# A change to a kernel

A Trainium2 kernel in raw Bass. Each change is traced through the code before it is run; then its result is given, and at the end why.

## The inputs

From the reference program:

~~~python
D_MODEL = 2048
BATCH = 1
SEQ = 256
DEPTH = 1
CHUNK = 64
Q_BLOCK = 128
SSM_WIDTH = 1024
SSM_GROUP = 16
SSM_GROUPS = SSM_WIDTH // SSM_GROUP
SSM_STATE = 64
ATTN_WIDTH = 1024
N_HEADS = 8
HEAD_DIM = ATTN_WIDTH // N_HEADS // 2
V_DIM = 2 * HEAD_DIM
IN_WIDTH = SSM_WIDTH + 3 * ATTN_WIDTH + 2 * D_MODEL
_FF_RAW = -(-8 * D_MODEL // 3)
D_FF = -(-_FF_RAW // 256) * 256
N_BUCKETS = 32
MAX_DISTANCE = 128
RMS_EPS = 1e-6
SUBLN_EPS = 1e-5
DEPTH_2 = 2
CONV_DIM = 512
CONV_K = 3
MLA_HEADS = 8
QK_NOPE = 128
QK_ROPE = 64
QK_HEAD = QK_NOPE + QK_ROPE
V_DIM_2 = 128
MLA_DIM = MLA_HEADS * V_DIM_2
Q_LORA = 512
KV_LORA = 256
ROPE_THETA = 10000.0
RWKV_HEADS = 8
RWKV_N = 64
RWKV_DIM = RWKV_HEADS * RWKV_N
DECAY_LORA = 64
A_LORA = 64
RWKV_SHIFT_SIZES = (RWKV_DIM, DECAY_LORA, RWKV_DIM, RWKV_DIM, A_LORA)
RWKV_SHIFT_DIM = 3 * RWKV_DIM + DECAY_LORA + A_LORA
RWKV_GN_EPS = 64e-5
MIX_DIM = CONV_DIM + MLA_DIM + RWKV_DIM
IN_TOTAL = sum(IN_SIZES)
LN_EPS = 1e-5
def setup_inputs(seed=0):
    out = dict(first_inputs(seed))
    for name, value in second_inputs(seed + 1).items():
        if name != "x":
            out[name + "_2"] = value
    return out
def setup_inputs(seed=0):
    import zlib
    import numpy as np
    out = dict(_drawn_inputs(seed))
    spreads = {}
    factors = {'norm1_w': 2.839,
     'lam_re': 64.0,
     'lam_im': 33.704,
     'log_step': 23.081,
     'ssm_b_re': 45.528,
     'ssm_b_im': 45.331,
     'ssm_c_re': 47.096,
     'ssm_c_im': 47.136,
     'b_glu': 8.0,
     'q_norm_w': 5.386,
     'k_norm_w': 5.582,
     'lambda_k1': 2.677,
     'lambda_k2': 4.225,
     'subln_w': 5.797,
     'norm2_w': 3.679,
     'q_norm_g_2': 8.0,
     'kv_norm_g_2': 8.0,
     'rwkv_w0_2': 3.111,
     'rwkv_w2_2': 5.172,
     'rwkv_k_k_2': 64.0,
     'rwkv_k_a_2': 5.894,
     'rwkv_gn_g_2': 46.576,
     'rwkv_gn_b_2': 48.081}
    for name, (base, spread) in spreads.items():
        noise = np.random.default_rng([zlib.crc32(name.encode()), seed]).standard_normal(out[name].shape)
        drawn = base * np.exp(spread * noise) if base else spread * noise
        out[name] = __import__('jax').numpy.asarray(drawn.astype(out[name].dtype))
    for name, factor in factors.items():
        out[name] = (out[name] * factor).astype(out[name].dtype)
    return out
~~~

## The kernel

This version passes the check below. Parts that the changes do not touch are left out, as marked.

~~~python
from contextlib import ExitStack
import numpy as np
import concourse.bass as bass
from concourse import mybir
F32 = mybir.dt.float32
F32R = mybir.dt.float32r
I32 = mybir.dt.int32
ALU = mybir.AluOpType
ACT = mybir.ActivationFunctionType
AXX = mybir.AxisListType.X
MUL, ADD, SUB, MAX = ALU.mult, ALU.add, ALU.subtract, ALU.max
T = 256
# ... lines 13 to 25 left out
MATS = ["ident", "flip", "bd", "ones", "si", "eye", "lv01", "lv23", "lv45", "zero", "causal", "rot"]
COLS = ["eps6", "eps5", "epsg", "halfpi", "sgn", "nsgn", "par0", "par1", "half0", "half1", "freq"]
# ... lines 28 to 30 left out
def constants():
    s, t = np.meshgrid(np.arange(128), np.arange(128), indexing="ij")
    row, low = s % 64, t % 64
    m = {
        "ident": s == t, "flip": s + t == 127, "bd": s // 64 == t // 64, "ones": s >= 0,
# ... lines 36 to 53 left out
class Marks:
    def __init__(self, sem, *names):
        self.sem, self.per, self.made_so_far = sem, len(names), 0
        self.at = {n: i + 1 for i, n in enumerate(names)}
    def __call__(self, name, turn=0):
        return self.sem, self.per * turn + self.at[name]
    def made(self, name, turn=0):
        self.made_so_far += 1
        assert self.made_so_far == self.per * turn + self.at[name], (name, turn)
        return self.sem
# ... lines 64 to 94 left out
def v3(a, n):
    return a.rearrange("p (a b) -> p a b", a=n)
# ... lines 97 to 103 left out
def program(nc, A, out, ctx):
    def sem(name):
        return ctx.enter_context(nc.semaphore(name))
    def marks(name, *names):
        return Marks(sem(name), *names)
# ... lines 109 to 112 left out
    B = [banks[:, 512 * i:512 * i + 512] for i in range(8)]
# ... lines 114 to 118 left out
    at = [0]
# ... lines 120 to 127 left out
    def alloc(name, n):
        return place(name, n)[:, :]
    class Pair:
        def __init__(self, name, n):
            self.both = v3(place(name + "_hl", 2 * n, F32R)[:, :], 2)
# ... lines 133 to 139 left out
        def lo_f(self, a, b):
            return self.l[:, a:b].bitcast(F32)
        def tile(self, k):
            return self.hi(256 * k, 256 * k + 256), self.lo(256 * k, 256 * k + 256)
        def tiles(self, k):
            return self.both[:, :, 256 * k:256 * k + 256]
    cst = alloc("cst", NCONST)
    M = {k: cst[:, 128 * i:128 * i + 128] for i, k in enumerate(MATS[:4])}
    M.update({k: cst[:, NFIRST + 128 * i:NFIRST + 128 * i + 128] for i, k in enumerate(MATS[4:])})
    iota, reset = cst[:, 512:512 + T], cst[:, 512 + T:512 + 3 * T]
    K = {k: cst[:, 512 + 3 * T + i:512 + 3 * T + i + 1] for i, k in enumerate(COLS)}
    ident, eye, halves = M["ident"], M["eye"][:, 0:64], cst[:, 512 + 3 * T + COLS.index("half0"):512 + 3 * T + COLS.index("half0") + 2]
    two_blocks = NFIRST + 128 * (MATS.index("zero") - 4)
    MASK = cst[:, two_blocks:two_blocks + 256]
    LV = [M[f"lv{n // 2 * 2}{n // 2 * 2 + 1}"][:, 64 * (n % 2):64 * (n % 2) + 64] for n in range(6)]
# ... lines 155 to 160 stand in the diff
    PARTS_AT = at[0]
    wp = [Pair(f"wp{i}", 1024) for i in range(PARTS)]
    sqr = [alloc(f"sqr{i}", 512) for i in range(2)]
    rsd = alloc("rsd", 256)
    lamc = alloc("lamc", 8)
    dg, ss, bns, mv, rs = rsd, alloc("ss", 8), alloc("bns", 48), alloc("mv", 8), alloc("rs", 8)
    PHASE = like_the_parts()
    at[0] = (ARENA - 384) // 8 * 8
    prow = [alloc("prow0", 128), alloc("prow1", 128)]
    first_row = alloc("first_row", 128)
    PC, rows_, nrow = {"norm1": 0}, [], 16
    def param(key, pieces):
        nonlocal nrow
        n = pieces[0][0]
        if nrow // 128 != (nrow + n - 1) // 128:
# ... lines 176 to 196 left out
    for k, n, vec in (("w0", 4, A["rwkv_w0_2"]), ("a0", 4, A["rwkv_a0_2"]), ("kk", 4, A["rwkv_k_k_2"]),
# ... lines 198 to 200 left out
                      ("kvg", 2, A["kv_norm_g_2"]), ("lng", 16, A["ln_g_2"]), ("lnb", 16, A["ln_b_2"])):
# ... lines 202 to 204 left out
    at[0] = PHASE
    sgsA, vM, uT = v3(alloc("sgsA", 2048), 8), v3(alloc("vM", 2048), 2), v3(alloc("uT", 2048), 8)
# ... lines 207 to 215 left out
    X1, X2 = v3(alloc("X1", 1024), 8), v3(alloc("X2", 1024), 8)
    BP = [alloc("BP0", 1024), alloc("BP1", 1024)]
    BT = [alloc(f"BT{i}", 256) for i in range(2)]
    CT = [v3(alloc(f"CT{i}", 384), 3) for i in range(2)]
# ... lines 220 to 222 left out
    tb, tbl, lamv, lt = alloc("tb", 32), alloc("tbl", 384), v3(alloc("lamv", 256), 4), alloc("lt", 128)
    at[0] = UNITS
# ... lines 225 to 227 left out
    at[0] = SCR
    sga, sgsB = v3(alloc("sga", 4096), 16), v3(alloc("sgsB", 2048), 8)
    AFTER = at[0]
    aT = v3(alloc("aT", 2048), 8)
    Hb = v3(alloc("Hb", 2048), 8)
    nrm = [(alloc(f"nsq{i}", 512), alloc(f"nsd{i}", 512)) for i in range(2)]
    DE = [(alloc(f"dE0{i}", 384), alloc(f"dE1{i}", 384), alloc(f"dpT{i}", 384), alloc(f"dst{i}", 16)) for i in range(2)]
    at[0] = QK
    YP = Pair("YP", 2048)
    at[0] = AFTER
# ... lines 238 to 241 left out
    at[0] = PHASE
    FF = Pair("FF", 44 * T)
    gt = [alloc(f"gt{i}", 512) for i in range(4)]
    at[0] = (ARENA - 1024) // 8 * 8
    ang, nn, cosT, sinT = alloc("ang", T), alloc("nn", T), alloc("cosT", T), alloc("sinT", T)
    at[0] = (ARENA - 1024) // 8 * 8
    csq = alloc("csq", 2 * T)
    at[0] = PHASE
    mixT = v3(flat(xt), 16)
    LAYER = at[0]
    w2a2 = alloc("w2a2", 512)
    rx, kx, vx = v3(alloc("rx", 1024), 4), v3(alloc("kx", 1024), 4), v3(alloc("vx", 1024), 4)
    rg, wa, kpe = v3(alloc("rg", 1024), 4), alloc("wa", T), alloc("kpe", T)
    ckv, cq = v3(alloc("ckv", 512), 2), v3(alloc("cq", 1024), 4)
    mg, cu = v3(alloc("mg", 2048), 8), v3(alloc("cu", 1024), 4)
# ... lines 257 to 270 left out
        b["XX"] = b["SA"].rearrange("p (q k s) -> p q k s", q=2, k=2)
        b["X"], b["XT"] = b["XX"][:, :, 0, :], b["XX"][:, :, 1, :]
        b["AU"] = [pair(rx, c), pair(kx, c)]
        b["FT"], b["ST"], b["yo"], b["v"] = b["t0"], b["kk"], b["kb"], b["a"]
        RB.append(b)
    at[0] = LAYER
    MXr, MXc = Pair("MXr", 1024), Pair("MXc", 1024)
    at[0] = LOCAL
    qn, kn = v3(alloc("qn", 2048), 8), v3(alloc("kn", 2048), 8)
    vM2 = v3(alloc("vM2", 2048), 2)
    qp = v3(alloc("qp", 1024), 4)
    rtmp, kp2 = alloc("rtmp", 512), alloc("kp2", T)
    ME = [(alloc(f"mP{i}", 384), alloc(f"mpT{i}", 384), alloc(f"mst{i}", 8)) for i in range(2)]
    OWN = like_the_parts()
    CQ, CK = Pair("CQ", 1024), Pair("CK", 512)
    at[0] = OWN
# ... lines 287 to 292 stand in the diff
    def cols(name, n, W, c0, KT, home, **kw):
        for c in range(n):
            add(f"{name}{c}", W, [(c0 + 512 * c, 512)], KT, home, **kw)
    w1 = A["w_in"][0]
    cols("u", 2, w1, 0, 16, "AV")
    cols("q", 2, w1, 1024, 16, "AA", tokens=True)
    cols("k", 2, w1, 2048, 16, "AA", tokens=True)
    cols("v", 2, w1, 3072, 16, "AV", tokens=True)
    cols("gs", 4, w1, 4096, 16, "AA", tokens=True)
    cols("ga", 4, w1, 6144, 16, "AA", tokens=True)
    cols("glu", 2, A["w_glu"][0], 0, 8, "AA")
    cols("pa", 4, A["w_proj_attn"][0], 0, 8, "VV", tokens=True)
    cols("ps", 4, A["w_proj_ssm"][0], 0, 8, "VV", tokens=True)
    cols("wo", 4, A["w_out"][0], 0, 16, "VV", tokens=True)
    for c in range(11):
# ... lines 308 to 329 left out
    for i, j in enumerate(jobs):
        j.banks = (0, 1) if i % 2 == 0 else (2, 3)
        for m in range(0, j.KT, 2):
            k, p = (j.first + m) % j.KT, len(PIECE)
            filled[p % RAW] += 16 * len(j.pieces)
            PIECE.append((j, k, filled[p % RAW], m + 2 == j.KT))
            STEP += [(j, k, p, 0, m == 0), (j, k + 1, p, 1, False)]
        OF[j.name], ENDS[j.name], j.over = j, len(STEP), len(PIECE)
        j.freed = []
        for h in j.home:
            na, nv = na + (h == "A"), nv + (h == "V")
            j.freed.append((h, na if h == "A" else nv))
        NA[j.name], NV[j.name] = na, nv
    NP = len(PIECE)
    s_raw = [sem(f"s_raw{i}") for i in range(RAW)]
    s_ones, s_cst, s_pos, s_n1, s_par = sem("s_ones"), sem("s_cst"), sem("s_pos"), sem("s_n1"), sem("s_par")
    s_x = [sem("s_x0"), sem("s_x1")]
# ... lines 347 to 352 stand in the diff
    EV = {"A": s_evA, "V": s_evV}
    def freed(j, i):
        h, n = OF[j].freed[i]
        return EV[h], n
    def emptied(e, name):
        e.wait_ge(s_evA, NA[name])
        e.wait_ge(s_evV, NV[name])
    def over(name):
        return s_mm, OF[name].over
    XQ, XS, XA, XD = marks("x_sq", "q"), marks("x_sum", "s"), marks("x_root", "s"), marks("x_diag", "r", "d")
# ... lines 363 to 368 stand in the diff
    SSP, SLT, SA = marks("ssm_p", "x"), marks("ssm_t", "lam"), marks("ssm_a", "dt", "mag", "fa", "cs")
    SV = marks("ssm_v", "li", "th", "tmp", "n1", "n2", "f1", "f2", "f3", "f4", "f5", "t2", "den", "rd", "nr", "u2",
               "fr0", "v2", "fi0", "fi", "re2", "re", "im2", "im", "bp")
    BPJ, CPJ, WTR = marks("bproj", "b"), marks("cproj", "c"), marks("wtr", "t")
    TA, WT, GEL = marks("turn_a", "p", "w", "co"), marks("wt", "w"), marks("gelu", "g")
    TU, ROT, YV = marks("turn_v", "fr", "st"), marks("rot", "z", "zi"), marks("ssm_y", "y")
    SCN = marks("scan", "s", "si", "co")
    DP, DA, DB, DN = marks("tbl", "t"), marks("dn_sq", "q"), marks("dn_t", "t"), marks("dn_v", "n")
    DQ, DR, DC = marks("dn_root", "s"), marks("dn_rec", "r"), marks("dn_c", "c")
    def qk_block(m):
        x = qT if m < 4 else kT
        return x[:, 512 * (m % 4):512 * (m % 4) + 512]
    DL, DLA = marks("lam_v", "l1", "l2", "l3", "lam", "hb"), marks("lam_a", "e")
    SC, EXP, TR, PT, OVP = marks("sc", "m0", "m1"), marks("exp", "e0", "e1"), marks("ptr", "t"), marks("pT", "p"), marks("pv", "o")
    DS = marks("soft", "mx0", "mx1", "rc0", "rc1", "lm", "e1", "p")
    OE, OSD, OQ, ONP, ONV = marks("o_a", "o"), marks("o_sd", "s"), marks("o_sq", "q"), marks("o_t", "n"), marks("o_v", "r", "o")
    HALF, HLF = ("xo30", "xo31"), marks("half", "h")
    YSA, YSV, ASA, ASV = marks("y_hi", "h"), marks("y_lo", "l"), marks("a_hi", "h"), marks("a_lo", "l")
    GV, GA, YSL = marks("glu_v", "g"), marks("glu_hi", "h"), marks("glu_lo", "l")
    GSP, MTN, MSA, MSV = marks("m_p", "a"), marks("m_turn", "t"), marks("m_hi", "h"), marks("m_lo", "l")
    FTN, FSA, FSV = marks("f_turn", "t"), marks("f_hi", "h"), marks("f_lo", "l")
    ROV, ROA = marks("ang_v", "c", "f", "n1", "n2", "c1", "c2", "c3", "s", "m"), marks("ang_a", "sin", "abs", "cos")
    MV, MA = marks("misc_v", "w1", "w2"), marks("misc_a", "t")
    SH, CH, CG = marks("shift", "a", "b", "c", "d"), marks("conv", "a", "b", "c"), marks("cgate", "g")
    BXA, BXV, RXA, RXV = marks("c_hi", "h"), marks("c_lo", "l"), marks("r_hi", "h"), marks("r_lo", "l")
    CQA, CQP = marks("c_sq", "q0", "q1", "k0"), marks("c_sum", "q", "k")
    RPE, RV_, RPO = marks("rope_t", "r"), marks("rope_v", "a", "d"), marks("rope_p", "c")
    MSC, MEX, MTR, MPT, MOV = marks("msc", "s"), marks("mexp", "e"), marks("mtr", "t"), marks("mpT", "p"), marks("mpv", "o")
    MX, MS = marks("msoft_x", "mx"), marks("msoft", "rc", "p")
    MOE, MXA, MXV = marks("mo_v", "o"), marks("mo_hi", "h"), marks("mo_lo", "l")
    RT = [marks(f"rw_t{c}", "l1", "l2", "kk", "kr", "rk", "vt", "pb0", "pb1", "ta", "tb", "pk0", "pk1", "tk", "L0", "q",
                "p1", "xx1", "xt1", "p2", "xx2", "xt2", "p3", "xx3", "xt3", "p4", "xx4", "xt4", "p5", "xt5",
                "au0", "au1", "rf0", "rf1", "s0", "s1", "s2", "y0", "y1", "mean", "var", "vr") for c in range(2)]
    RV = [marks(f"rw_v{c}", "cum", "sg", "t1", "mx", "rt", "kp0", "kp", "kk", "kb", "rr", "bti", "bh", "rk", "bon",
                "pb0", "pb1", "la", "pk0", "pk1", "x0", "q", "xs", "xt1", "xt2", "xt3", "xt4", "xt5",
                "au1", "rp0", "ft0", "rp1", "ft1", "s0", "s1", "s2", "yc", "rv", "g1", "g2", "out") for c in range(2)]
    RA = [marks(f"rw_a{c}", "sg", "a", "n", "em", "ec", "ew", "ei", "vt", "ta", "tb", "tk", "p1", "p2", "p3", "p4", "p5",
                "au0", "y0", "y1", "sd") for c in range(2)]
    RG = [marks(f"rw_p{c}", "kk0", "t0", "at", "kti", "kh", "xt0", "m1", "m2", "m3", "m4", "m5", "ft", "v") for c in range(2)]
# ... lines 408 to 422 left out
    def _(e):
# ... lines 424 to 440 left out
        for i, name in enumerate(("lam_re", "lam_im")):
            e.dma_start(lam[i][0:32, :], A[name][0].rearrange("(n q) p -> n (q p)", q=2)).then_inc(s_s5, 16)
        e.dma_start(step, A["log_step"][0].partition_broadcast(128)).then_inc(s_s5, 16)
        for d, name in ((br, "ssm_b_re"), (bi, "ssm_b_im")):
            src = A[name][0].rearrange("(n q) p c -> q p n c", q=2)
            for q in range(2):
                e.dma_start(d[64 * q:64 * q + 64, :].rearrange("p (n c) -> p n c", n=32), src[q]).then_inc(s_s5, 16)
        cv = lambda n: A[n][0].rearrange("g c p -> (g c) p").rearrange("(i q) p -> q i p", q=128)
        for p in range(4, NP):
            if p == 6:
                for d, name in ((X1, "ssm_c_re"), (X2, "ssm_c_im")):
                    for q in range(2):
                        e.dma_start(d[:, :, 64 * q:64 * q + 64], cv(name)).then_inc(s_c5, 16)
            elif p == 8:
                e.dma_start(posi[:, :], A["positions_2"][0].partition_broadcast(128)).then_inc(s_pos, 16)
                e.dma_start(cst[:, NFIRST:NCONST], A["consts"][:, NFIRST:NCONST]).then_inc(s_cst, 16)
            for l, name in enumerate(("fd3", "xo30")):
                if p == OF[name].over + 8:
                    e.wait_ge(*over(name))
# ... lines 460 to 467 stand in the diff
    @blk.tensor
    def _(e):
        at, taken = Pace(ENDS), {}
        def bank(b, s, value):
            if b in taken:
                e.wait_ge(*taken[b])
            taken[b] = (s, value)
        def mm(o, lhsT, rhs, start, stop):
            return e.matmul(o, lhsT, rhs, start=start, stop=stop, skip_group_check=True)
        def operand(j, k):
            n, l = j.name[:-1], j.name[-1]
            if j.name == "u0" and k % 2 == 0:
                e.wait_ge(*NL("l", k // 2))
            elif j.name == "fg0" and k % 2 == 0:
                e.wait_ge(*NL("l", 8 + k // 2))
# ... lines 483 to 522 left out
        def step(t):
            j, k, p, i, first = STEP[t]
            end, w = t + 1 == ENDS[j.name], wp[p % PARTS]
            if first:
                for m, b in enumerate(j.banks):
# ... lines 528 to 564 left out
        def turned_x(stage, g):
# ... lines 566 to 573 left out
            for k in range(2):
                for t in range(2):
# ... lines 576 to 578 left out
                    else:
                        last = e.transpose(B[b][:, o:o + 128], src, ident)
            last.then_inc(XTR.made("t", n), 1)
        def turned_f(c):
            e.wait_ge(*freed(f"fu{c}", 1))
            for i in range(2):
                b, m = 4 + (2 * c + i) % 4, 2 * c + i
                bank(b, *FSV("l", m))
                for k in range(2):
                    for t in range(2):
                        o = 256 * i + 128 * k
                        last = e.transpose(B[b][:, 256 * k + 128 * t:256 * k + 128 * t + 128], gt[2 * (c % 2) + t][:, o:o + 128], ident)
                last.then_inc(FTN.made("t", m), 1)
        def turned_m(c):
            e.wait_ge(*GSP("a", 2 * c + 1))
            for i in range(2):
                b, m = 4 + (2 * c + i) % 4, 2 * c + i
                bank(b, *MSV("l", m))
                for k in range(2):
                    for t in range(2):
                        o = 256 * i + 128 * k
                        last = e.transpose(B[b][:, 256 * k + 128 * t:256 * k + 128 * t + 128], pair(sgs(c), t)[:, o:o + 128], ident)
# ... lines 601 to 611 left out
        e.transpose(B[5][:, 0:16], first_row[0:16, :], ident[0:16, 0:16]).then_inc(PCP.made("c1"), 1)
# ... lines 613 to 616 left out
        e.transpose(B[5][:, 0:128], prow[0], ident)
        e.transpose(B[5][:, 128:256], prow[1], ident).then_inc(PCP.made("c2"), 1)
# ... lines 619 to 621 left out
        e.transpose(B[5][:, 0:32], lam[0][0:32, :], ident[0:32, 0:32])
        e.transpose(B[5][:, 32:64], lam[1][0:32, :], ident[0:32, 0:32]).then_inc(SLT.made("lam"), 1)
# ... lines 624 to 626 left out
        def s_weights(i):
# ... lines 628 to 630 left out
            e.transpose(B[7][:, 0:128], BP[0][:, 128 * i:128 * i + 128], ident)
            e.transpose(B[7][:, 128:256], BP[1][:, 128 * i:128 * i + 128], ident)
            e.transpose(B[7][:, 256:384], X1[:, i, :], ident)
            e.transpose(B[7][:, 384:512], X2[:, i, :], ident).then_inc(WTR.made("t", i), 1)
        def s_result(i):
            bank(6, *YV("y", i))
            e.wait_ge(*SCN("co", 2 * i + 1))
            for m, (w, x, part) in enumerate(((0, 0, 0), (1, 0, 1), (2, 1, 1), (1, 1, 0))):
# ... lines 639 to 643 left out
        for t in range(16):
            i, r = t // 2, 2 * (t % 2)
            if t == 0:
                emptied(e, "u1")
# ... lines 648 to 665 left out
        for m in range(8):
# ... lines 667 to 669 left out
            for i in range(4):
                tr = e.transpose(B[b][:, 128 * i:128 * i + 128], qk_block(m)[:, 128 * i:128 * i + 128], ident)
            tr.then_inc(DB.made("t", m), 1)
            main(at.share(1.75))
        def d_scores(c, u):
# ... lines 675 to 680 left out
            for m, rw in enumerate(rows):
                mm(B[4 + m][:, 0:128], qh[rw, 0, h, :], kh[rw, 0, h, :], True, False)
            for m, rw in enumerate(rows):
                mm(B[4 + m][:, 128:384], qh[rw, 1, h, :], kh[rw, :, h, :], False, True).then_inc(SC.made(f"m{m}", k), 1)
        def turned(b, P, s, release):
            bank(b, *release)
            for i in range(3):
                tr = e.transpose(B[b][:, 128 * i:128 * i + 128], P[:, 128 * i:128 * i + 128], ident)
# ... lines 689 to 692 left out
        for what, u in DIFF_TURNS:
            for c in range(2):
# ... lines 695 to 700 left out
                elif what[0] == "O":
# ... lines 702 to 704 left out
                    emptied(e, "v1")
# ... lines 706 to 739 left out
        def r_stage(l, c, i):
# ... lines 741 to 746 left out
            def blocks(z, left, right):
                for m in range(8):
                    w = slice(64 * m, 64 * m + 64)
                    for h in half:
                        r_ = right[h, w] if right is not None else ident[h, h]
# ... lines 752 to 765 left out
            def by_channel(z, x):
                for n in range(4):
                    for q in range(2):
                        last = mm(B[z][half[q], 128 * n:128 * n + 128], x[:, 2 * n + q:2 * n + q + 1].broadcast_to([128, 64]),
                                  ident, n == 0, n == 3)
                return last
            def turned(z, tile):
                for n in range(4):
                    tr = e.transpose(B[z][:, 128 * n:128 * n + 128], tile(n), ident)
# ... lines 775 to 815 left out
            elif i == 5:
                bank(a, *A_("ta", l))
                for n in range(4):
                    for q in range(2):
                        for h in range(2):
                            last = mm(B[a][half[h ^ q], 128 * n + 64 * q:128 * n + 64 * q + 64], AR[:, 2 * n + h, 0:64], ident[:, half[q]],
# ... lines 822 to 834 left out
            elif i == 8:
# ... lines 836 to 841 left out
                for h in range(2):
                    last = mm(B[b][half[1 - h], 256:512], ident[half[h], half[h]], X["LA"][half[h], 256:512], False, True)
                last.then_inc(P_.made("q", l), 1)
            elif 9 <= i < 19 and i % 2:
# ... lines 846 to 849 left out
                crossing(0, v3(X["LB"] if lev % 2 else X["LA"], 2), X["X"], True).then_inc(P_.made(f"p{lev}", l), 1)
            elif 9 <= i < 19:
# ... lines 852 to 856 left out
                if lev < 5:
                    crossing(0, X["XT"], v3(X["P"], 2), False).then_inc(P_.made(f"xx{lev}", l), 1)
                    main(at.share(1))
                    e.wait_ge(*P_(f"xx{lev}", l))
                for q in range(2):
                    for n in range(4):
                        w, o = slice(64 * n, 64 * n + 64), 256 + 64 * n
                        for h in half:
                            last = mm(B[a + q][h, o:o + 64], v3(X["P"], 2)[h, q, w], X["XT"][h, q, w], n == 0, n == 3)
# ... lines 866 to 940 left out
        for l in range(2):
# ... lines 942 to 957 left out
            emptied(e, f"pq{l}")
# ... lines 959 to 964 left out
            emptied(e, f"kn1{l}")
            main(at.share(2))
            for what, u in MLA_TURNS:
                for c in range(2):
                    h, k = MLA_HEADS[c][u], 8 * l + 2 * u + c
                    P, pT, _ = ME[c]
                    if what == "S" and c == 0:
                        two = [(B[4 + i], MLA_HEADS[i][u], slice(64 * (MLA_HEADS[i][u] % 2), 64 * (MLA_HEADS[i][u] % 2) + 64)) for i in range(2)]
                        e.wait_ge(*RV_("d", 3 * l + 2))
                        for i, (b, g, _) in enumerate(two):
# ... lines 975 to 979 left out
                        for i, (b, g, rw) in enumerate(two):
# ... lines 981 to 983 left out
                    elif what == "T":
                        e.wait_ge(*MS("p", k))
                        turned(4 + c, P, MTR.made("t", k), MPT("p", k))
                    else:
                        if u % 2 == 0:
                            bank(6 + c, *MOE("o", 4 * l + 2 * (u // 2) + c))
                        e.wait_ge(*MPT("p", k))
                        emptied(e, f"vn1{l}")
                        attended(6 + c, vM2, h, pT, 256 * (h % 2), u % 2 == 0, MOV.made("o", k))
                        if u % 2:
                            main(at.until(f"mg{h // 4}{l}"))
                    main(at.share(MLA_SHARE[what]))
            main(at.until(f"cb{l}"))
            at.limit(f"xo3{l}")
            main(at.until(f"xo3{l}"))
# ... lines 999 to 1004 stand in the diff
        tt, ts, stt = e.tensor_tensor, e.tensor_scalar, e.scalar_tensor_tensor
        def least(d, x, y, scale, m):
            return e.tensor_tensor_reduce(d, x, y, scale, 3.0e38, ADD, ALU.min, m)
        def lo(d, src, hi):
            return tt(d, src, hi, SUB)
        def split(p):
            r, q = slot_of(p)
            e.wait_ge(s_hi, p + 1)
            lo(wp[q].lo(0, 1024), raw[r], wp[q].hi_f(0, 1024)).then_inc(s_lo, 1)
        def evac(j):
            n, l = j.name[:-1], j.name[-1]
            b = [B[x] for x in j.banks]
            if n not in ("gs", "ga", "glu", "rg", "cg", "mg0", "mg1") and n[:2] != "fg" and j.name not in HALF:
                e.wait_ge(*over(j.name))
            if n in HOME:
# ... lines 1020 to 1044 left out
            elif n in ("wo", "fd"):
                c = int(l)
                for i in range(2):
# ... lines 1048 to 1053 left out
                    else:
                        stt(out=x, in0=b[i], scalar=rs[:, 2 + i:3 + i], in1=x, op0=MUL, op1=ADD).then_inc(s_evV, 1)
# ... lines 1056 to 1061 left out
            elif n == "misc":
# ... lines 1063 to 1066 left out
                stt(out=wa[:, 1:256], in0=p[:, 0:255], scalar=col(f"muw{l}"), in1=wa[:, 1:256], op0=MUL, op1=ADD).then_inc(MV.made("w2", l), 1)
                e.tensor_copy(kpe, b[0][:, 256:512]).then_inc(s_evV, 1)
            elif n in ("rk", "rv", "rr"):
# ... lines 1070 to 1072 left out
                for i in range(2):
# ... lines 1074 to 1077 left out
                    for q in range(2):
                        m = 2 * i + q
                        e.wait_ge(*SH("abcd"[m], turn))
                        last = stt(out=dst[:, m, 1:256], in0=b[i][:, 256 * q:256 * q + 255], scalar=col(f"{key}{l}", m),
                                   in1=dst[:, m, 1:256], op0=MUL, op1=ADD)
                    last.then_inc(s_evV, 1)
            elif n == "ch":
# ... lines 1085 to 1088 left out
                for i in range(2):
                    e.wait_ge(s_evV, j.freed[i][1])
                    for m in (2 * i, 2 * i + 1):
# ... lines 1092 to 1094 left out
                        stt(out=cy[:, m, 1:256], in0=cu[:, m, 0:255], scalar=col(f"conv{l}", 4 + m), in1=cy[:, m, 1:256],
                            op0=MUL, op1=ADD).then_inc(CH.made("b", turn), 1)
                        e.wait_ge(*CH("b", turn))
                        stt(out=cy[:, m, 2:256], in0=cu[:, m, 0:254], scalar=col(f"conv{l}", m), in1=cy[:, m, 2:256],
                            op0=MUL, op1=ADD).then_inc(CH.made("c", turn), 1)
            elif n == "cb":
                for i in range(2):
                    m = 2 * int(l) + i
                    e.wait_ge(*CG("g", m))
                    tt(pair(cy, i), pair(cy, i), b[i], MUL).then_inc(s_evV, 1)
                    e.wait_ge(*BXA("h", m))
                    lo(MXc.lo(512 * i, 512 * i + 512), pair(cy, i), MXc.hi_f(512 * i, 512 * i + 512)).then_inc(BXV.made("l", m), 1)
            elif n in ("xo0", "xo1", "xo2", "xo3"):
                c, l = int(n[2]), int(l)
                e.wait_ge(s_xr[c], 16 * (l + 1))
                for i in range(2):
                    if j.name in HALF:
                        e.wait_ge(*(over(j.name) if i else HLF("h", HALF.index(j.name))))
                    x = xr[:, i, 512 * c:512 * c + 512]
                    stt(out=x, in0=x, scalar=4.0 ** 0.25, in1=b[i], op0=MUL, op1=ADD).then_inc(s_evV, 1)
# ... lines 1115 to 1120 stand in the diff
                if i:
                    if p + 3 < NP and not (t + 1 == ENDS[j.name] and j.name == "xo30"):
                        split(p + 3)
                    if t + 1 == ENDS[j.name]:
                        evac(j)
        def norm(key, x, wkey, dst, fence=0):
            first, n, ev = NORM[key]
            e.wait_ge(*RSA("s", ev))
            e.reciprocal(rsd[:, 0:256], rsd[:, 0:256]).then_inc(RSV.made("r", ev), 1)
            e.wait_ge(*RSV("r", ev))
            if fence:
                e.drain().then_inc(s_fence, 1)
                e.wait_ge(s_fence, fence)
            for i in range(n + 1):
                if i < n:
                    if i > 1:
                        e.wait_ge(*normed(key, i - 2))
                    for k in (2 * i, 2 * i + 1):
                        last = stt(out=sqr[i % 2][:, 256 * (k % 2):256 * (k % 2) + 256], in0=x[:, k, :], scalar=col(wkey, k),
# ... lines 1140 to 1149 left out
        def roots(stage):
            e.wait_ge(*XQ("q", 8 * stage + 7))
            e.tensor_reduce(rs[:, 0:2], v3(ss, 2), AXX, ADD).then_inc(XS.made("s", stage), 1)
            e.wait_ge(*XA("s", stage))
            e.reciprocal(rs[:, 2:4], rs[:, 2:4]).then_inc(XD.made("r", stage), 1)
            e.wait_ge(*XD("r", stage))
            if stage == 0:
                for t in range(2):
                    last = ts(dg[:, 128 * t:128 * t + 128], ident, rs[:, 2 + t:3 + t], None, MUL)
                last.then_inc(XD.made("d", stage), 1)
        def rest_of_x(stage, g):
            n, b, w = 8 * stage + g, B[4 + g % 4], slice(512 * g, 512 * g + 512)
            e.wait_ge(*NH("h", n))
            if stage < 2:
                for k in range(2):
                    w = slice(512 * g + 256 * k, 512 * g + 256 * k + 256)
                    last = stt(out=XX.lo(w.start, w.stop), in0=b[:, 256 * k:256 * k + 256], scalar=col(("norm1", "norm2")[stage], 2 * g + k),
                               in1=XX.hi_f(w.start, w.stop), op0=MUL, op1=SUB)
# ... lines 1168 to 1204 left out
        e.tensor_reduce(lamc[:, 0:2], v3(lt, 2), AXX, ADD).then_inc(DL.made("l2"), 1)
# ... lines 1206 to 1208 left out
        ts(n_, n_, MAGIC, None, SUB).then_inc(SV.made("n2"), 1)
        e.wait_ge(*SV("n2"))
        stt(out=f, in0=n_, scalar=-C1, in1=th, op0=MUL, op1=ADD).then_inc(SV.made("f1"), 1)
        e.wait_ge(*SV("f1"))
        stt(out=f, in0=n_, scalar=-C2, in1=f, op0=MUL, op1=ADD).then_inc(SV.made("f2"), 1)
        e.wait_ge(*SV("f2"))
        stt(out=f, in0=n_, scalar=-C3, in1=f, op0=MUL, op1=ADD).then_inc(SV.made("f3"), 1)
# ... lines 1216 to 1240 left out
        tt(fi, t1_, t2_, SUB).then_inc(SV.made("fi0"), 1)
# ... lines 1242 to 1252 left out
        tt(m3, m1, m2, SUB).then_inc(SV.made("re"), 1)
        e.wait_ge(*DLA("e"))
        tt(lamc[:, 4:5], lamc[:, 2:3], lamc[:, 3:4], SUB).then_inc(DL.made("l3"), 1)
        e.wait_ge(*DL("l3"))
        ts(lamc[:, 4:5], lamc[:, 4:5], 0.2, None, ADD).then_inc(DL.made("lam"), 1)
# ... lines 1258 to 1277 left out
        def rest_of_angle(t):
# ... lines 1279 to 1281 left out
            stt(out=u["fr"], in0=u["fr"], scalar=MAGIC, in1=u["si"], op0=SUB, op1=SUB).then_inc(TU.made("st", t), 1)
        def s_result(t):
            if t % 2:
                i = t // 2
                e.wait_ge(*CPJ("c", i))
                stt(out=yT[:, i, :], in0=uT[:, i, :], scalar=col("ssmd", i), in1=B[6][:, 0:256], op0=MUL, op1=ADD).then_inc(YV.made("y", i), 1)
        two = lambda a: v3(a, 2)
# ... lines 1289 to 1293 left out
        for t in range(16):
            u, (zi_, p_) = sets[t % 2], turns[t % 4]
            frames = lambda key: v3(u[key], 2).unsqueeze(2).broadcast_to([128, 2, 2, 256])
# ... lines 1297 to 1311 left out
            tt(zi[:, :, 1, :], zi[:, :, 1, :], z[:, :, 0, :], SUB).then_inc(ROT.made("zi", t), 1)
# ... lines 1313 to 1337 left out
        for m in range(10):
            if m < 8:
                x = v3(qk_block(m), 8)
# ... lines 1341 to 1345 left out
        def d_scores(c, u):
# ... lines 1347 to 1364 left out
            ts(st[:, 6:8], st[:, 6:8], lamc[:, 4:5], None, MUL).then_inc(DS.made("lm", k), 1)
# ... lines 1366 to 1370 left out
            for q, w in ((0, slice(0, 128)), (1, slice(128, 384))):
                last = stt(out=E0[:, w], in0=E0[:, w], scalar=st[:, 2 + q:3 + q], in1=E1[:, w], op0=MUL, op1=SUB)
            last.then_inc(DS.made("p", k), 1)
        for what, u in DIFF_TURNS:
            for c in range(2):
# ... lines 1376 to 1379 left out
                elif what == "N":
# ... lines 1381 to 1385 left out
                    stt(out=pair(aT, p), in0=pair(aT, p), scalar=col("subln"), in1=sd, op0=MUL, op1=MUL).then_inc(ONV.made("o", p), 1)
# ... lines 1387 to 1430 left out
        ts(nn, nn, MAGIC, None, SUB).then_inc(ROV.made("n2"), 1)
        for i, c in enumerate((C1, C2, C3)):
            e.wait_ge(*ROV(("n2", "c1", "c2")[i]))
            stt(out=ang, in0=nn, scalar=-c, in1=ang, op0=MUL, op1=ADD).then_inc(ROV.made(f"c{i + 1}"), 1)
# ... lines 1435 to 1447 left out
        def r_stage(l, c, i):
# ... lines 1449 to 1455 left out
            if i == 1:
# ... lines 1457 to 1459 left out
                tt(X["sg"], X["cum"], X["sg"], SUB).then_inc(V_.made("sg", l), 1)
                tt(n8(X["t1"]), n8(X["cum"])[:, :, 63:64].broadcast_to([128, 8, 64]), n8(X["cum"]), SUB).then_inc(V_.made("t1", l), 1)
# ... lines 1462 to 1465 left out
            elif i == 2:
# ... lines 1467 to 1472 left out
                stt(out=X["kp"], in0=X["kp"], scalar=1.0, in1=kc, op0=ADD, op1=MUL).then_inc(V_.made("kp", l), 1)
# ... lines 1474 to 1476 left out
                stt(out=X["kb"], in0=X["kk"], scalar=-1.0, in1=X["a"], op0=MUL, op1=MUL).then_inc(V_.made("kb", l), 1)
# ... lines 1478 to 1484 left out
                for j in range(2):
                    x, rk = own(X["t0"], "rk", j)
                    last = stt(out=x, in0=rc[:, 256 * j:256 * j + 256], scalar=rk, in1=X["kp"][:, 256 * j:256 * j + 256], op0=MUL, op1=MUL)
# ... lines 1488 to 1508 left out
            elif 9 <= i < 19 and i % 2 == 0:
# ... lines 1510 to 1514 left out
                if lev < 5:
                    tt(v3(X["SA"], 2), v3(X["SA"], 2), v3(banks[:, 2048 + 1024 * c:3072 + 1024 * c], 2), ADD).then_inc(V_.made(f"xt{lev}", l), 1)
# ... lines 1517 to 1533 left out
            elif i == 25:
                e.wait_ge(*P_("mean", l))
                stt(out=X["yo"], in0=a, scalar=-1.0 / 64, in1=X["yo"], op0=MUL, op1=ADD).then_inc(V_.made("yc", l), 1)
# ... lines 1537 to 1539 left out
            elif i == 27:
                e.wait_ge(*P_("vr", l))
                for j in range(2):
                    x, g = own(X["yo"], "gng", j)
                    last = stt(out=x, in0=x, scalar=g, in1=a[:, 256 * j:256 * j + 256], op0=MUL, op1=MUL)
                last.then_inc(V_.made("g1", l), 1)
                e.wait_ge(*V_("g1", l))
                for j in range(2):
                    x, g = own(X["yo"], "gnb", j)
                    last = stt(out=x, in0=x, scalar=g, in1=X["bon"][:, 256 * j:256 * j + 256], op0=ADD, op1=ADD)
# ... lines 1550 to 1555 left out
        for l in range(2):
# ... lines 1557 to 1634 left out
            for i in range(2):
                e.wait_ge(*LNS("b", 8 * l + 6 + i))
                last = e.bn_aggr(mv[:, 2 * i:2 * i + 2], bns[:, 24 * i:24 * i + 24])
            last.then_inc(LNR.made("m", l), 1)
            e.wait_ge(*LNA("s", l))
            e.reciprocal(rs[:, 4:6], rs[:, 4:6]).then_inc(LNR.made("r", l), 1)
            e.wait_ge(*LNR("r", l))
            if l == 0:
                at.limit("mg01")
                for g in range(10):
                    c = (g + 1) // 2
                    if g < 8 and (g == 0 or g % 2):
                        for t in range(2):
                            if c < 4:
                                x = xr[:, t, 512 * c:512 * c + 512]
                                ts(x, x, mv[:, 2 * t:2 * t + 1], rs[:, 4 + t:5 + t], SUB, MUL).then_inc(LX.made("x", 2 * c + t), 1)
                    if g == 1:
                        split(OF["xo30"].over + 2)
                    if 1 <= g < 9:
# ... lines 1654 to 1667 stand in the diff
        def act(o, x, func, bias=0.0, scale=1.0):
            return e.activation(o, x, func, bias=bias, scale=scale)
        def hi(d, src):
            return act(d, src, ACT.Copy)
        def split(p):
            r, q = slot_of(p)
            e.wait_ge(s_raw[r], PIECE[p][2])
            if p >= PARTS:
                e.wait_ge(s_mm, p - PARTS + 1)
            hi(wp[q].hi(0, 1024), raw[r]).then_inc(s_hi, 1)
        def squares(stage, at_, i, x):
            n = 8 * stage + i
            if n > 1:
                e.wait_ge(*XQ("q", n - 2))
            e.activation(sqr[i % 2], x, ACT.Square, bias=0.0, scale=1.0, accum_out=ss[:, at_:at_ + 1]).then_inc(XQ.made("q", n), 1)
        def roots(stage):
            e.wait_ge(*XS("s", stage))
            act(rs[:, 2:4], rs[:, 0:2], ACT.Sqrt, bias=K["eps6"], scale=1.0 / 2048).then_inc(XA.made("s", stage), 1)
# ... lines 1686 to 1704 left out
        def evac(j):
# ... lines 1706 to 1709 left out
            if n in HOME:
                act(pair(HOME[n], 2 * int(l)), b[0], ACT.Copy).then_inc(s_evA, 1)
            elif n in ("cq", "cc", "pq"):
                act(pair({"cq": cq, "cc": cu, "pq": qp}[n], 0), b[0], ACT.Copy).then_inc(s_evA, 1)
            elif n in ("nq0", "nq1", "kn0", "kn1"):
                act(pair(qn if n[0] == "n" else kn, 2 * int(n[2])), b[0], ACT.Copy).then_inc(s_evA, 1)
            elif n in ("q", "k"):
                for i in range(2):
# ... lines 1718 to 1725 left out
                    act(qk_block(m), b[i], ACT.Copy).then_inc(s_evA, 1)
            elif n == "v":
                c = int(l)
                act(vM[:, 0, 512 * c:512 * c + 512], b[0], ACT.Copy).then_inc(s_evA, 1)
            elif n in ("vn0", "vn1"):
                c = int(n[2])
                act(vM2[:, 0, 512 * c:512 * c + 512], b[0], ACT.Copy).then_inc(s_evA, 1)
# ... lines 1733 to 1758 left out
            elif n[:2] == "fg":
# ... lines 1760 to 1763 left out
                for i in range(2):
                    act(gt[2 * (c % 2) + i], b[i], ACT.Silu, scale=rs[:, 2 + i:3 + i]).then_inc(s_evA, 1)
            elif n == "misc":
                e.wait_ge(*MV("w2", int(l)))
                act(wa[0:64, :], wa[0:64, :], ACT.Tanh).then_inc(MA.made("t", int(l)), 1)
                act(flat(ckv), b[1], ACT.Copy).then_inc(s_evA, 1)
# ... lines 1770 to 1830 left out
        act(lamc[:, 2:4], lamc[:, 0:2], ACT.Exp).then_inc(DLA.made("e"), 1)
# ... lines 1832 to 1856 left out
        def s_weights(i):
# ... lines 1858 to 1861 left out
            act(BT[i % 2], B[7][:, 0:256], ACT.Copy)
            act(ct[:, 0:256], B[7][:, 256:512], ACT.Copy)
            act(ct[:, 256:384], B[7][:, 256:384], ACT.Copy, scale=-1.0).then_inc(WT.made("w", i), 1)
# ... lines 1865 to 1899 left out
        for what, u in DIFF_TURNS:
            for c in range(2):
# ... lines 1902 to 1904 left out
                elif what == "T":
                    e.wait_ge(*TR("t", k))
                    act(DE[c][2], B[4 + c][:, 0:384], ACT.Copy).then_inc(PT.made("p", k), 1)
                elif what == "OS":
                    d_scores(c, u + 1)
                elif what == "O":
                    e.wait_ge(*OVP("o", k))
                    act(pair(aT, p), B[6 + c], ACT.Copy).then_inc(OE.made("o", p), 1)
# ... lines 1913 to 1966 left out
        def r_stage(l, c, i):
# ... lines 1968 to 1987 left out
            elif i == 3:
                e.wait_ge(*P_("vt", l))
                e.wait_ge(*V_("rr", l))
                act(X["Vt"], b, ACT.Copy).then_inc(A_.made("vt", l), 1)
            elif i == 5:
# ... lines 1993 to 1995 left out
                act(n8(X["AQ"])[:, :, 0:64], n8(a), ACT.Copy).then_inc(A_.made("ta", l), 1)
                e.wait_ge(*P_("tb", l))
                PB = X["PB"].rearrange("p (q n k s) -> p n q k s", q=2, n=4, k=3)
                act(PB[:, :, :, 2, :], b.rearrange("p (n q s) -> p n q s", n=4, q=2), ACT.Copy).then_inc(A_.made("tb", l), 1)
            elif i == 7:
                e.wait_ge(*P_("tk", l))
                act(X["KH"], a, ACT.Copy).then_inc(A_.made("tk", l), 1)
            elif 9 <= i < 19 and i % 2:
                lev = (i - 7) // 2
                e.wait_ge(*P_(f"p{lev}", l))
                act(v3(X["P"], 2), both(4 + 2 * c, 0), ACT.Copy).then_inc(A_.made(f"p{lev}", l), 1)
            elif 9 <= i < 17:
                main(at.share(1))
            elif i == 19:
                e.wait_ge(*P_("au0", l))
                act(X["AU"][0], a, ACT.Copy).then_inc(A_.made("au0", l), 1)
            elif i == 24:
                for h, z in ((0, a), (1, b)):
                    e.wait_ge(*P_(f"y{h}", l))
                    act(by_chunk(X["yo"])[:, :, h, :], n4(z[:, 0:256]), ACT.Copy).then_inc(A_.made(f"y{h}", l), 1)
# ... lines 2016 to 2020 left out
        for l in range(2):
# ... lines 2022 to 2052 left out
            for what, u in MLA_TURNS:
# ... lines 2054 to 2063 left out
                for c in range(2):
                    k, (P, pT, st) = 8 * l + 2 * u + c, ME[c]
                    if what == "T":
                        e.wait_ge(*MTR("t", k))
                        act(pT, B[4 + c][:, 0:384], ACT.Copy).then_inc(MPT.made("p", k), 1)
                    elif what == "O" and u == 3:
                        main(at.until(f"mg1{l}"))
                        high_o(c, 3)
                    main(at.share(MLA_SHARE[what]))
            main(at.until(f"cb{l}"))
            at.limit(f"xo3{l}")
            main(at.until(f"xo2{l}"))
            e.preload_act_table(ACT.Sqrt)
            main(at.until(f"xo3{l}"))
            e.wait_ge(*LNR("m", l))
            act(rs[:, 4:6], v3(mv[:, 0:4], 2)[:, :, 1], ACT.Sqrt, bias=K["eps5"], scale=1.0).then_inc(LNA.made("s", l), 1)
            if l == 0:
                at.limit("mg01")
                for g in range(10):
                    if g < 8:
# ... lines 2084 to 2089 stand in the diff
        tt = e.tensor_tensor
        def main(steps):
            for t in steps:
                j = STEP[t][0]
                if t + 1 < ENDS[j.name]:
                    continue
                n, l = j.name[:-1], j.name[-1]
                if n == "ps":
                    c = int(l)
                    for i in range(2):
                        m = 2 * c + i
                        e.wait_ge(s_evV, j.freed[i][1])
                        tt(pair(sgs(c), i), pair(sgs(c), i), pair(sga, m), ADD).then_inc(GSP.made("a", m), 1)
                elif n == "cg":
                    for i in range(2):
# ... lines 2105 to 2112 left out
        for i, name in enumerate(("lambda_q1", "lambda_k1", "lambda_q2", "lambda_k2")):
            e.dma_start(lamv[:, i, :], A[name][0].partition_broadcast(128)).then_inc(s_at, 16)
# ... lines 2115 to 2203 left out
        for l in range(2):
# ... lines 2205 to 2216 left out
            emptied(e, f"pq{l}")
# ... lines 2218 to 2220 left out
                w3 = lambda a: a.rearrange("p (n t) -> p n t", n=n)
                e.wait_ge(*RPE("r", turn))
                tt(w3(d), w3(x), wide3(cosT, n, 256), MUL).then_inc(RPO.made("c", turn), 1)
            main(at.share(2))
            at.limit(f"cb{l}")
            for what, u in MLA_TURNS:
                for c in range(2):
                    if what == "O" and u % 2:
                        main(at.until(f"mg{HEADS[c][u] // 4}{l}"))
                    main(at.share(MLA_SHARE[what]))
            main(at.until(f"cb{l}"))
            e.wait_ge(s_kept, 16 * (l + 1))
            e.wait_ge(*MXV("l", 4 * l + 3))
            for c in range(4):
                w = slice(512 * c, 512 * c + 512)
                if c:
                    e.wait_ge(*over(f"xo{c - 1}{l}"))
# ... lines 2238 to 2243 stand in the diff
                at.limit("mg01")
                e.wait_ge(*NL("l", 31))
                e.wait_ge(s_gb, 16 * 8)
                for m in range(8):
                    c, t = m // 2, m % 2
                    w = slice(512 * c, 512 * c + 512)
                    tt(xt[:, t, w], xr[:, t, w], lng[:, w], MUL).then_inc(YT.made("m", m), 1)
                    e.wait_ge(*YT("m", m))
                    tt(xt[:, t, w], xt[:, t, w], lnb[:, w], ADD).then_inc(YT.made("b", m), 1)
                e.wait_ge(*YT("b", 7))
                e.dma_start(tokens(kept[1]), xt).then_inc(s_kept, 16)
INS = ["x", "norm1_w", "w_in", "lam_re", "lam_im", "log_step", "ssm_b_re", "ssm_b_im", "ssm_c_re", "ssm_c_im", "ssm_d",
       "w_glu", "b_glu", "q_norm_w", "k_norm_w", "lambda_q1", "lambda_k1", "lambda_q2", "lambda_k2", "subln_w",
       "w_proj_ssm", "w_proj_attn", "w_out", "rel_bias", "norm2_w", "w_ffn_gate", "w_ffn_up", "w_ffn_down",
       "positions_2", "w_in_2", "conv_w_2", "q_norm_g_2", "w_uq_2", "kv_norm_g_2", "w_ukv_2", "rwkv_mu_2",
       "rwkv_w0_2", "rwkv_w2_2", "rwkv_a0_2", "rwkv_a2_2", "rwkv_k_k_2", "rwkv_k_a_2", "rwkv_r_k_2", "rwkv_gn_g_2",
       "rwkv_gn_b_2", "w_out_2", "ln_g_2", "ln_b_2"]
# ... lines 2261 to 2273 left out
~~~

## The check

Each version is built for the chip and then run in the instruction-level simulator with its race detector on. The run must end, and the outputs must be finite and agree with the reference within bounds. A version can fail by a data race, a semaphore race, a deadlock, NaN or inf, wrong values, a read of memory that it has not written, or a refusal by the build. The simulator fills memory that was never written with NaN and refuses most reads of bytes that still belong to an earlier tile. The race detector takes semaphore waits and drains, with what follows from them, as order. Queue order serves between TensorE's matmuls and transposes, except in the row-tile case below; on another engine it does not order a compute instruction's write after an earlier compute instruction's read, whatever the distance. It also counts as data races, when nothing orders them, two engines on one PSUM bank and 32-partition quadrant, reads included; two matmuls from different row tiles of one tiling mode into one bank and quadrant; and two Pool instructions in which different Q7 cores both read or both write the same 16 partitions, the cores being counted from each operand's start partition. A wait on an engine's compute instruction covers its earlier compute instructions. Most reads of SBUF or PSUM bytes last written under another tensor's name are refused, padding included.

## Change 1, to the kernel above

~~~diff
--- before.py
+++ after.py
@@ -155,6 +155,7 @@
     pcol = alloc("pcol", 256)
     omu = alloc("omu", 32)
     xt = v3(alloc("xt", 4096), 2)
+    XX_AT = at[0]
     XX = Pair("XX", 4096)
     RAW, PARTS = 4, 3
     raw = [alloc(f"raw{i}", 1024) for i in range(RAW)]
@@ -287,6 +288,8 @@
     MXa = Pair("MXa", 2048)
     at[0] = LOCAL
     xr, lng, lnb = v3(alloc("xr", 4096), 2), alloc("lng", 2048), alloc("lnb", 2048)
+    at[0] = XX_AT
+    gb, crow = alloc("gb", 2048), alloc("crow", 256)
     jobs = []
     def add(name, W, pieces, KT, home, **kw):
         jobs.append(Job(name, W, pieces, KT, home, **kw))
@@ -347,6 +350,7 @@
     s_back, s_s5, s_at, s_tp, s_sk, s_hb, s_lora, s_out = (sem("s_back"), sem("s_s5"), sem("s_at"), sem("s_tp"), sem("s_sk"), sem("s_hb"), sem("s_lora"),
                                              sem("s_out"))
     s_c5 = sem("s_c5")
+    s_gb2 = sem("s_gb2")
     s_kept, s_gb, s_xr = sem("s_kept"), sem("s_gb"), [sem(f"s_xr{c}") for c in range(4)]
     s_hi, s_lo, s_mm = sem("s_hi"), sem("s_lo"), sem("s_mm")
     s_evA, s_evV, s_fence = sem("s_evA"), sem("s_evV"), sem("s_fence")
@@ -363,6 +367,9 @@
     XTR, NH, NL, LY = marks("x_turn", "t"), marks("x_hi", "h"), marks("x_lo", "l"), marks("ln_y", "y")
     LNS, LNR, LX, YT = marks("ln_stat", "b"), marks("ln_mv", "m", "r"), marks("ln_x", "x"), marks("y_tok", "m", "b")
     LNA, OA, OUT = marks("ln_root", "s"), marks("out_a", "a"), marks("out_v", "o")
+    FIN, FNT, FNA, FNW = marks("fin_c", "one", "c"), marks("fin_t", "t"), marks("fin_row", "r"), marks("fin_w", "w")
+    LXG = marks("ln_xg", "g")
+    ENDING = [(3, 0), (3, 1)] + [(c, t) for c in range(3) for t in range(2)]
     RSA, RSV = marks("rstd_a", "s"), marks("rstd_v", "r")
     NST, NHI, NLV = marks("n_st", "s"), marks("n_hi", "h"), marks("n_lo", "l")
     PCP, PCV, ZERO = marks("pc_t", "c1", "c2"), marks("pc_v", "c1", "c2", "fix"), marks("zero", "z")
@@ -460,8 +467,7 @@
                     e.dma_start(w2a2[0:64, :], A["rwkv_w2_2"][l]).then_inc(s_lora, 16)
                     e.dma_start(w2a2[64:128, :], A["rwkv_a2_2"][l]).then_inc(s_lora, 16)
             weights(p)
-        for m in range(8):
-            c, t = m // 2, m % 2
+        for m, (c, t) in enumerate(ENDING):
             e.wait_ge(*OUT("o", m))
             e.dma_start(out[0, 128 * t:128 * t + 128, 512 * c:512 * c + 512], xr[:, t, 512 * c:512 * c + 512]).then_inc(s_out, 16)
         e.wait_ge(s_out, 16 * 8)
@@ -999,6 +1005,17 @@
             if l == 0:
                 at.limit("mg01")
                 entered(3)
+        e.wait_ge(*FIN("c"))
+        emptied(e, "cb1")
+        for t in range(2):
+            last = e.transpose(B[4][0:2, 128 * t:128 * t + 128], lamc[:, 2 * t:2 * t + 2], ident)
+        last.then_inc(FNT.made("t"), 1)
+        e.wait_ge(*FNA("r"))
+        e.wait_ge(s_gb2, 32)
+        for n, (c, t) in enumerate(ENDING[2:]):
+            if n > 2:
+                e.wait_ge(*OUT("o", n - 1))
+            mm(B[5 + n % 3], crow[0:2, 128 * t:128 * t + 128], gb[0:2, 512 * c:512 * c + 512], True, True).then_inc(FNW.made("w", n), 1)
     @blk.vector
     def _(e):
         at = Pace(ENDS)
@@ -1115,6 +1132,12 @@
                     m = 4 * i + c
                     e.wait_ge(s_evV, j.freed[i][1])
                     e.bn_stats(bns[:, 6 * m:6 * m + 6], xr[:, i, 512 * c:512 * c + 512]).then_inc(LNS.made("b", 8 * l + 2 * c + i), 1)
+                    if l and c < 3:
+                        e.wait_ge(*LNS("b", 8 * l + 2 * c + i))
+                        e.wait_ge(s_gb, 16 * 16)
+                        tt(x, x, lng[:, 512 * c:512 * c + 512], MUL).then_inc(LXG.made("g", 2 * c + i), 1)
+                if l and c == 0:
+                    e.memset(lamc[:, 0:4], 1.0).then_inc(FIN.made("one"), 1)
         def main(steps):
             for t in steps:
                 j, _, p, i, _ = STEP[t]
@@ -1654,14 +1677,21 @@
                         rest_of_x(3, g - 1)
                     if g > 1:
                         main(at.go(2))
-        for m in range(8):
-            c, t = m // 2, m % 2
+        e.wait_ge(*FIN("one"))
+        stt(out=lamc[:, 0:4].rearrange("p (t z) -> p t z", t=2)[:, :, 0], in0=v3(mv[:, 0:4], 2)[:, :, 0], scalar=-1.0, in1=rs[:, 4:6],
+            op0=MUL, op1=MUL).then_inc(FIN.made("c"), 1)
+        for m, (c, t) in enumerate(ENDING):
             w = slice(512 * c, 512 * c + 512)
             x = xr[:, t, w]
             e.wait_ge(s_gb, 16 * 16)
-            stt(out=x, in0=x, scalar=mv[:, 2 * t:2 * t + 1], in1=lng[:, w], op0=SUB, op1=MUL).then_inc(OA.made("a", m), 1)
-            e.wait_ge(*OA("a", m))
-            stt(out=x, in0=x, scalar=rs[:, 4 + t:5 + t], in1=lnb[:, w], op0=MUL, op1=ADD).then_inc(OUT.made("o", m), 1)
+            if c == 3:
+                stt(out=x, in0=x, scalar=mv[:, 2 * t:2 * t + 1], in1=lng[:, w], op0=SUB, op1=MUL).then_inc(OA.made("a", t), 1)
+                e.wait_ge(*OA("a", t))
+                stt(out=x, in0=x, scalar=rs[:, 4 + t:5 + t], in1=lnb[:, w], op0=MUL, op1=ADD).then_inc(OUT.made("o", m), 1)
+            else:
+                e.wait_ge(*LXG("g", 2 * c + t))
+                e.wait_ge(*FNW("w", m - 2))
+                stt(out=x, in0=x, scalar=rs[:, 4 + t:5 + t], in1=B[5 + (m - 2) % 3], op0=MUL, op1=ADD).then_inc(OUT.made("o", m), 1)
     @blk.scalar
     def _(e):
         at = Pace(ENDS)
@@ -2084,6 +2114,8 @@
                         rounded_x(3, g)
                     if g > 1:
                         main(at.go(2))
+        e.wait_ge(*FNT("t"))
+        act(crow[0:2, :], B[4][0:2, 0:256], ACT.Copy).then_inc(FNA.made("r"), 1)
     @blk.gpsimd
     def _(e):
         at = Pace(ENDS)
@@ -2238,6 +2270,9 @@
                 e.dma_start(xr[:, :, w], tokens(kept[l])[:, :, w]).then_inc(s_xr[c], 16)
                 e.dma_start(lng[:, w], A["ln_g_2"][l, w].partition_broadcast(128)).then_inc(s_gb, 16)
                 e.dma_start(lnb[:, w], A["ln_b_2"][l, w].partition_broadcast(128)).then_inc(s_gb, 16)
+            if l:
+                for i, name in enumerate(("ln_g_2", "ln_b_2")):
+                    e.dma_start(gb[i:i + 1, :], A[name][1:2, :]).then_inc(s_gb2, 16)
             at.limit(f"xo3{l}")
             main(at.until(f"xo3{l}"))
             if l == 0:
~~~

### Trace

**Step 1. Hunks, in order.**
- `XX_AT = at[0]` records the offset of `XX`.
- `gb` (2048 words) and `crow` (256) are laid over the first 2304 of the 8192 words of `XX`.
- New semaphore `s_gb2`.
- New marks `FIN` (one, c), `FNT`, `FNA`, `FNW`, `LXG`, and the order `ENDING` = (3,0),(3,1),(0,0),(0,1),(1,0),(1,1),(2,0),(2,1).
- Sync queue: the output DMAs follow `ENDING`.
- TensorE tail: two transposes of `lamc` into B[4], then six K=2 matmuls into B[5..7].
- VectorE evacuation of `xo*1`: for c<3, a wait on `s_gb`, a multiply of `x` by `lng`, and for c=0 a memset of `lamc[:, 0:4]`.
- VectorE tail: `FIN("c")`, then per-block finishes from either `lnb` or PSUM.
- ScalarE tail: B[4] copied to `crow`.
- Pool queue: two DMAs into `gb` after the loop over c in layer 1.

**Step 2. Does the new arithmetic give the old answer?** `lamc[:, 0]` and `lamc[:, 2]` become (mean·−1)·rstd for t=0 and t=1, and columns 1 and 3 are 1.0. The transpose for t puts row 0 = −mean·rstd and row 1 = ones at columns 128t. The matmul contracts two partitions: −mean·rstd·gamma + beta, with `gb` row 0 from `ln_g_2` and row 1 from `ln_b_2`. The last `stt` gives (x·gamma)·rstd + that. This equals the layer norm. `bn_stats` reads `x` before the in-place multiply, and the wait on `LNS("b", 8*l+2*c+i)` sits between them. Values agree.

**Step 3. Are `gb` and `crow` over live bytes of `XX`?** The `gb` DMAs follow the c=3 turn of the Pool loop, which has waited on `over("xo21")`. That is a TensorE count past the pieces of earlier jobs, so TensorE reads of `XX` queued before are finished; VectorE's reads through `XX.hi_f` feed those matmuls. `crow[0:2]` is written by ScalarE before TensorE waits `FNA("r")`, and TensorE waits `s_gb2` 32 = two DMAs of 16. Writers precede readers under the new names, on the printed lines.

**Step 4. Are the new operands legal?** Transposing a [128, 2] fp32 slice writes B[4][0:2, ...]. The matmul has K=2, M=128, N=512 fp32, which is exactly one 2 KiB bank. ScalarE reads PSUM and writes SBUF. VectorE's final `stt` has one PSUM tensor and one SBUF tensor, within the one-PSUM-input rule in the Trainium skill (PSUM page). For n=3, TensorE waits `OUT("o", 2)`, which is the finish of n=0 on B[5] (m=2); n=5 waits for m=4, which read B[7]. The rotation of three banks holds.

**Step 5. Marks.** `FIN` makes "one" at 1 and "c" at 2. `LXG` runs g=0..5 with index 2c+i. `OA` is now made twice, turns 0 and 1. `FNW` makes 0..5, and VectorE waits m−2 = 0..5. The counts match the waits.

**Step 6. Can the new `s_gb` wait be met where it stands?** The line in the evacuation is `e.wait_ge(s_gb, 16 * 16)`, first reached in `evac` of `xo01` with i=0. The increments are on the Pool queue, inside `for c in range(4)`:
`e.dma_start(lng[:, w], ...).then_inc(s_gb, 16)` and the same for `lnb`. Each c gives 32.
- Layer 0: four turns, 128 in all, which matches the passing wait `s_gb, 16 * 8`.
- Layer 1, c=0: 160.
- Layer 1, c=1: first `e.wait_ge(*over("xo01"))`, then 192.
- Layer 1, c=2: first waits `over("xo11")`, then 224.
- Layer 1, c=3: first waits `over("xo21")`, then 256.

So the value 256 requires TensorE to have finished `xo11` and `xo21`. In the old code the wait for 256 stood only in the tail, after all four jobs.

**Step 7. Can TensorE finish `xo11` while VectorE is parked in `xo01`?** `over(name)` is `s_mm, OF[name].over`, with `over` equal to the number of pieces through that job. VectorE's `main` does, at each odd step, `split(p + 3)` and then, at the job's end, `evac(j)`. Let P be `OF["xo01"].over`. At the last step p = P−1, so the low halves exist through piece P+2. MIX_DIM is 512 + 1024 + 512 = 2048, so an `xo` job has KT = 16 and 8 pieces: `xo11` is pieces P to P+7. Pieces P+3 to P+7 need a `lo(...)` and an `s_lo` increment that only VectorE issues, later in its own queue than the blocked wait. TensorE's exact wait on `s_lo` is in lines left out, but `wp` has `PARTS = 3` slots and the low half of a piece is part of its operand, so TensorE cannot validly run `xo11` past three pieces.

**Step 8. Is there a second lock on the same loop?** `xo21` shares banks with `xo01` because `j.banks` alternates by job and `xo*1` are consecutive, (0,1) and (2,3). The bank of i=1 is released by `stt(...).then_inc(s_evV, 1)` of i=1, which sits behind the i=0 block's wait in the same `for i in range(2)` body. That release cannot happen either. It holds back `xo21`, whose completion is what the c=3 DMAs wait for.

**Step 9. Could another increment lift `s_gb` to 256?** Every printed `s_gb` increment is one of the two DMAs above, and the 16·8 and 16·16 waits agree with eight per layer. The new `gb` DMAs use `s_gb2` and come after the loop. With Pool stopped at c=2, `s_gb` rests at 192 against 256.

**Step 10. The cycle.** VectorE in `evac("xo01")` waits for Pool's c=3 DMAs; Pool waits for TensorE through `xo11`; TensorE waits for VectorE's split of piece P+3. Each queue issues in order, so nothing behind the wait can go ahead. No timing opens the loop.

**Step 11. Remaining neighbour.** The memset of `lamc[:, 0:4]` meets earlier accesses that VectorE had waited out: `DLA("e")` and `DL("l3")`. It is reached only after the stuck wait, so it does not matter first.

**Step 12. Forecast.** The final arithmetic, the banks and the overlay of `XX` close on the printed lines. The wait for all sixteen gain and bias loads at the first `xo` evacuation of layer 1 depends on progress that the same queue must supply. The run is expected to stop with VectorE, Pool and TensorE waiting on each other, on every schedule and before any new tail code runs.

Verdict before the run: it deadlocks (chance of passing: 4 in 100).

### Result

The version deadlocked.

~~~text
DeadlockException: Deadlock detected!
simulate(): machine quiescent with 44 timeline(s) still parked — deadlock:
  core 0 I-17583: parked on SemWait { wait: SyncWait { sync_type: semaphore, id: 128, ant_name: Some("s_lo"), wait_mode: sem_ge_imm, wait_value: Some(720), wait_reg: None }, receive_overhead_ns: 29 }
  core 0 I-17601: 
~~~

## Trying a fix

Steps 6, 7 and 10 found this loop; the parked `s_lo` wait for 720 fits their missing split, though the message is cut. A repair can wait per block, 16 * (10 + 2 * c). Pool must also hold later loads until earlier ones land, since `s_gb` is shared.

~~~diff
--- before.py
+++ after.py
@@ -1135,5 +1135,5 @@
                     if l and c < 3:
                         e.wait_ge(*LNS("b", 8 * l + 2 * c + i))
-                        e.wait_ge(s_gb, 16 * 16)
+                        e.wait_ge(s_gb, 16 * (10 + 2 * c))
                         tt(x, x, lng[:, 512 * c:512 * c + 512], MUL).then_inc(LXG.made("g", 2 * c + i), 1)
                 if l and c == 0:
@@ -2268,4 +2268,5 @@
                 if c:
                     e.wait_ge(*over(f"xo{c - 1}{l}"))
+                    e.wait_ge(s_gb, 16 * (8 * l + 2 * c))
                 e.dma_start(xr[:, :, w], tokens(kept[l])[:, :, w]).then_inc(s_xr[c], 16)
                 e.dma_start(lng[:, w], A["ln_g_2"][l, w].partition_broadcast(128)).then_inc(s_gb, 16)
~~~

VectorE now waits for 160, 192 and 224, each supplied without a later job finishing. Pool's waits for those totals put each later increment after the counted ones, so no uncounted load can fill a count. Pool waits only for its own issued DMAs, which adds no cycle. The overlay of `XX` and the new tail ran in no earlier check and remain the main risk. Chance of passing: 80 in 100.

The patched version passed the check.

The run confirms that no wait closes a loop and no race is reported; the patched version was not run on a chip. It cures the fault but adds more order than needed: Pool also waits in layer 0, where VectorE reads no `s_gb` count in `evac`, and each `xr` load now waits for the earlier gain and bias loads. "Pool must also hold later loads" is too strong: ordering the later loads after VectorE's wait, or a semaphore per block, would also serve.

## Why change 1 failed

The rule comes from the code: a queue cannot wait for what needs its own later instructions. Before the change the wait for all sixteen loads stood only in the tail, behind every `split` and `evac` of VectorE. A chip would hang too (not run); the Trainium skill's page "Debugging Trainium Hangs" lists unsatisfiable semaphore waits as a cause.

The trace in hindsight. Steps 6 and 7 decided it, and both hold. If the wait for `s_lo` at 720 is TensorE's for piece 719, P would be 716 (an inference; the job list is left out). Step 7 took 16 row blocks and 8 pieces per job from MIX_DIM, and steps 7 and 8 took the `xo` jobs as consecutive; both rest on left-out lines, as does TensorE's exact `s_lo` wait, which step 7 said. The patched version keeps the overlay, K=2 matmuls and bank rotation of steps 2 to 5, so the check accepts them; the chip is not settled by that.

To carry over. When a semaphore wait is added to a queue or moved earlier in it, list what each increment that the wait still lacks depends on, directly or through other queues, and check that none of it needs later instructions of the queue that now waits.
